# A change to a kernel

A Trainium2 kernel in raw Bass. Each change is traced through the code before it is run; then its result is given, and at the end why.

## The inputs

From the reference program:

~~~python
D_MODEL = 2048
BATCH = 1
SEQ = 512
DEPTH = 1
DEC_BATCH = 8
DEC_SEQ = 4
PAST_LEN = 4096
PAGE_SIZE = 128
D_MIX = D_MODEL
D_POOL = D_MIX // 2
POOL_WINDOWS = (2, 4, 8, 16)
POOL_GROUP = D_POOL // len(POOL_WINDOWS)
MAX_WIN = max(POOL_WINDOWS)
POOL_STATE = MAX_WIN - 1
D_SGU = D_MIX - D_POOL
SGU_HEADS = 8
SGU_HEAD_DIM = D_SGU // SGU_HEADS
CHUNK = 128
D_IN = D_POOL + 2 * D_SGU
MEM_LEN = 256
MEM_HEADS = 4
MEM_HEAD_DIM = D_MODEL // MEM_HEADS
PEER_HEADS = 8
PEER_N_KEYS = 128
PEER_N_EXPERTS = PEER_N_KEYS * PEER_N_KEYS
PEER_QUERY_DIM = 256
PEER_HALF = PEER_QUERY_DIM // 2
PEER_TOPK = 16
PEER_BLOCK = 128
ALPHA = (2.0 * DEPTH) ** 0.25
BETA = (8.0 * DEPTH) ** -0.25
LN_EPS = 1e-5
kernel_name = "hybrid_pool_sgu_peer_mem_decode_step"
_drawn_inputs = setup_inputs
def setup_inputs(seed: int = 0) -> dict:
    key = jax.random.key(seed)
    ks = jax.random.split(key, 32)
    def nrm(k, shape, scale=1.0):
        return jax.random.normal(k, shape, dtype=jnp.float32) * scale
    L, D = DEPTH, D_MODEL
    return {
        'x_prompt': nrm(ks[0], (BATCH, SEQ, D)),
        'x_sample': nrm(ks[1], (DEC_BATCH, DEC_SEQ, D)),
        'mem_prompt': nrm(ks[2], (BATCH, MEM_LEN, D)),
        'cache_pool': nrm(ks[3], (L, DEC_BATCH, POOL_STATE, D_POOL)),
        'cache_mem_k': nrm(ks[4], (L, DEC_BATCH, MEM_LEN, MEM_HEADS, MEM_HEAD_DIM)),
        'cache_mem_v': nrm(ks[5], (L, DEC_BATCH, MEM_LEN, MEM_HEADS, MEM_HEAD_DIM), BETA),
        'w_in': nrm(ks[6], (L, D, D_IN), D ** -0.5),
        'pool_w': nrm(ks[7], (L, len(POOL_WINDOWS), POOL_GROUP, POOL_GROUP), POOL_GROUP ** -0.5),
        'pool_scale': 1.0 + nrm(ks[8], (L, D_POOL), 0.02),
        'sgu_ln_g': 1.0 + nrm(ks[9], (L, D_SGU), 0.02),
        'sgu_ln_b': nrm(ks[10], (L, D_SGU), 0.02),
        'sgu_w': nrm(ks[11], (L, SGU_HEADS, CHUNK, CHUNK), CHUNK ** -0.5),
        'sgu_b': 1.0 + nrm(ks[12], (L, SGU_HEADS, CHUNK), 0.02),
        'w_out': nrm(ks[13], (L, D_MIX, D), BETA * D_MIX ** -0.5),
        'ln1_g': 1.0 + nrm(ks[14], (L, D), 0.02),
        'ln1_b': nrm(ks[15], (L, D), 0.02),
        'w_mq': nrm(ks[16], (L, D, D), D ** -0.5),
        'w_mk': nrm(ks[17], (L, D, D), D ** -0.5),
        'w_mv': nrm(ks[18], (L, D, D), BETA * D ** -0.5),
        'w_mo': nrm(ks[19], (L, D, D), BETA * D ** -0.5),
        'ln2_g': 1.0 + nrm(ks[20], (L, D), 0.02),
        'ln2_b': nrm(ks[21], (L, D), 0.02),
        'peer_wq': nrm(ks[22], (L, D, PEER_HEADS * PEER_QUERY_DIM), D ** -0.5),
        'peer_subkeys': nrm(ks[23], (L, 2, PEER_N_KEYS, PEER_HALF), PEER_HALF ** -0.5),
        'peer_u': nrm(ks[24], (L, PEER_N_EXPERTS, D), D ** -0.5),
        'peer_v': nrm(ks[25], (L, PEER_N_EXPERTS, D), BETA),
        'ln3_g': 1.0 + nrm(ks[26], (L, D), 0.02),
        'ln3_b': nrm(ks[27], (L, D), 0.02),
    }
def setup_inputs(seed=0):
    import zlib
    import numpy as np
    out = dict(_drawn_inputs(seed))
    spreads = {}
    factors = {'sgu_ln_g': 7.86,
     'sgu_ln_b': 8.426,
     'sgu_b': 2.792,
     'ln3_g': 24.166,
     'ln3_b': 23.602,
     'pool_scale': 3.002}
    for name, (base, spread) in spreads.items():
        noise = np.random.default_rng([zlib.crc32(name.encode()), seed]).standard_normal(out[name].shape)
        drawn = base * np.exp(spread * noise) if base else spread * noise
        out[name] = __import__('jax').numpy.asarray(drawn.astype(out[name].dtype))
    for name, factor in factors.items():
        out[name] = (out[name] * factor).astype(out[name].dtype)
    return out
~~~

## The kernel

This version passes the check below. Parts that the changes do not touch are left out, as marked.

~~~python
from contextlib import ExitStack
import concourse.bass as bass
from concourse import mybir
ALU = mybir.AluOpType
ACT = mybir.ActivationFunctionType
AX = mybir.AxisListType
F32 = mybir.dt.float32
FR = mybir.dt.float32r
U32 = mybir.dt.uint32
P = 128
D = 2048
KC = D // P
SEQ = 512
NT = SEQ // P
DB, DS = 8, 4
NS = DB * DS
T = SEQ + NS
HT = T // 2
# ... lines 19 to 23 left out
MEM = 256
# ... lines 25 to 28 left out
NK = 128
S = P
N = SEQ - S
# ... lines 32 to 36 left out
AHEAD = 56
# ... lines 38 to 45 left out
MK0, MV0, V0, U0, A0, WO0, MQ0, MO0, WQ0, NPANEL = 0, 16, 32, 40, 48, 56, 72, 88, 104, 120
BASE = 16512
XB = KC * T * 4
H_HI, H_LO, Y_HI, Y_LO = (BASE + n * XB for n in range(4))
RAW = BASE + 4 * XB
W_HI = RAW + 2 * D * 4
W_LO = W_HI + 2 * D * 4
CST = W_LO + 2 * D * 4
TMP = CST + 2368
TOP = 229344
def program(nc, a, o):
    ctx = ExitStack()
    with ctx:
        def at(name, offset, shape, dt=F32):
            size = 4
            for s in shape[1:]:
                size *= s
            assert offset + size <= TOP, name
            return nc.alloc_sbuf_tensor_at(name, shape, dt, offset=offset)
        def sem(name):
            return ctx.enter_context(nc.semaphore(name))
# ... lines 67 to 82 left out
        inv_n = at("inv_n", CST + 2016, [P, 4, 16])
        cnt = at("cnt", CST + 2272, [P, 16])
        mu = at("mu", TMP, [P, 2, HT])
        rs = at("rs", TMP + 2176, [P, 2, HT])
# ... lines 87 to 93 left out
        pl = ctx.enter_context(nc.psum_tensor("pl", [P, 2, 512], F32))
        k_scr = nc.dram_tensor("k_scr", [KC, P, MEM], F32).ap()
# ... lines 96 to 108 left out
        panel_done = sem("panel_done")
# ... lines 110 to 118 left out
        kt_stored = sem("kt_stored")
        nat_stored = [sem("nat_stored0"), sem("nat_stored1")]
        nsem = {"mu": sem("norm_mu"),
                "mu_out": sem("norm_mu_out"),
                "xc": sem("norm_xc"),
                "sq": sem("norm_sq"),
                "var": sem("norm_var"),
# ... lines 126 to 130 left out
                "used": sem("norm_used")}
        shift_done, shift_out = sem("shift_done"), sem("shift_out")
        part_r = sem("part_r")
        class Norm:
            def __init__(self, k, base, n, slots=2):
                self.k, self.base, self.n, self.slots = k, base, n, slots
            def wait(self, eng, name, count):
                before = self.k if name in ("mu", "mu_out", "veps", "std") else self.base
                if name == "hi":
                    before -= 8 if self.k else 0
                eng.wait_ge(nsem[name], before + count)
        sgu_norm, norm1, norm2 = Norm(0, 0, 8), Norm(1, 8, 16, 3), Norm(2, 24, 16, 3)
        block = ctx.enter_context(nc.Block())
        def pe_panel(pe, u, x_hi, x_lo, first=False, n=T, middle=None):
# ... lines 145 to 157 left out
            last.then_inc(panel_done, 1)
        def act_split(act, u, first=False):
            s = u[1]
            act.wait_ge(raw_in[s], u[2])
            if not first:
                act.wait_ge(panel_done, u[0] - 1)
            nc.scalar.activation(w_hi[:, s], raw[:, s], ACT.Copy).then_inc(hi_ready, 1)
        def act_split_ahead(act, u):
            s = u % 2
            act.wait_ge(raw_in[s], num(u)[2])
            act.wait_ge(panel_done, u - 2 - s)
            nc.scalar.activation(wx_hi[s][:, :, :], raw[:, s], ACT.Copy).then_inc(hi_ready, 1)
        def dve_split_ahead(dve, u):
            s = u % 2
            dve.wait_ge(hi_ready, u + 1)
            nc.vector.tensor_tensor(wx_lo[s][:, :, :], raw[:, s], wx_hi[s][:, :, :].bitcast(F32),
                                    ALU.subtract).then_inc(lo_ready, 1)
        def dve_split(dve, u):
            s = u[1]
            dve.wait_ge(hi_ready, u[0] + 1)
            nc.vector.tensor_tensor(w_lo[:, s], raw[:, s], w_hi[:, s].bitcast(F32),
                                    ALU.subtract).then_inc(lo_ready, 1)
# ... lines 180 to 194 left out
        def act_norm(act, nm, gain, bias, buf, hi_out=None, after=None):
            nm.wait(act, "mu", 1)
            nc.scalar.activation(mu[:, :, :], pl[:, :, 0:HT], ACT.Copy).then_inc(nsem["mu_out"], 1)
            for c in range(nm.n):
                nm.wait(act, "xc", c + 1)
                if c >= 2:
                    nm.wait(act, "var", c - 1)
                nc.scalar.activation(sq[:, c % 2], buf[:, c, :].rearrange("p (b t) -> p b t", b=2),
                                     ACT.Square).then_inc(nsem["sq"], 1)
            act_apply(act, nm, gain, bias, hi_out, after)
        def act_apply(act, nm, gain, bias, hi_out=None, after=None):
            nm.wait(act, "veps", 1)
            nc.scalar.activation(rs[:, :, :], rs[:, :, :], ACT.Sqrt).then_inc(nsem["std"], 1)
            for c in range(nm.n + 1):
                if c < nm.n:
                    nm.wait(act, "yt", c + 1)
                    if c >= nm.slots:
                        nm.wait(act, "used", c - nm.slots + 1)
                    nc.scalar.activation(ya[:, c % nm.slots, :], yt[:, c % 2, :], ACT.Identity,
                                         scale=gain[:, c:c + 1], bias=bias[:, c:c + 1]).then_inc(nsem["ya"], 1)
                if hi_out is not None and c >= 1:
                    nm.wait(act, "ya", c)
                    nc.scalar.activation(hi_out[:, c - 1, :], ya[:, (c - 1) % nm.slots, :], ACT.Copy).then_inc(nsem["hi"], 1)
                if after is not None:
                    after(c)
        def flat(x):
            return x.rearrange("p b t -> p (b t)")
        def dve_norm(dve, nm, buf, lo_out=None, hi=None, after=None):
            nm.wait(dve, "mu_out", 1)
            for c in range(nm.n):
                nc.vector.tensor_tensor(buf[:, c, :], buf[:, c, :], flat(mu[:, :, :]), ALU.subtract).then_inc(nsem["xc"], 1)
            nm.wait(dve, "var", nm.n)
            nc.vector.tensor_scalar(rs[:, :, :], pl[:, :, 0:HT], EPS, None, ALU.add).then_inc(nsem["veps"], 1)
            dve_apply(dve, nm, buf, lo_out, hi, after)
        def dve_apply(dve, nm, buf, lo_out=None, hi=None, after=None, less=False):
            nm.wait(dve, "std", 1)
            nc.vector.reciprocal(rs[:, :, :], rs[:, :, :])
            dve.drain()
            for c in range(nm.n + 2):
# ... lines 234 to 240 stand in the diff
                        .then_inc(nsem["yt"], 1)
                if lo_out is not None and c >= 2:
                    k = c - 2
                    nm.wait(dve, "hi", k + 1)
                    nc.vector.tensor_tensor(lo_out[:, k, :], ya[:, k % nm.slots, :], hi[:, k, :].bitcast(F32),
                                            ALU.subtract).then_inc(nsem["used"], 1)
                if after is not None:
                    after(c)
        def act_shift(act, k):
            act.wait_ge(shift_done, k)
            nc.scalar.activation(mu[:, :, :], pl[:, :, 0:HT], ACT.Copy, scale=float(KC)).then_inc(shift_out, 1)
        def act_square(act, nm, c, slot, buf=r, squares=sq):
            nm.wait(act, "xc", c + 1)
            if not isinstance(c, int) or c >= 2:
                nm.wait(act, "var", c - 1)
            nc.scalar.activation(squares[:, slot], buf[:, bass.ds(c, 1), :].rearrange("p x (b t) -> p (x b) t", b=2),
                                 ACT.Square).then_inc(nsem["sq"], 1)
        def act_summed(act, u0, nm, split):
# ... lines 259 to 265 left out
                elif not isinstance(u[0], int) or c >= 3:
                    act_square(act, nm, c - 1, 1 - u[1])
            pairs(act, u0, KC, body, skip_first=4)
            act_split(act, num(u0 + KC + 1))
            act_square(act, nm, KC - 1, 1)
            act_mean(act, nm)
# ... lines 272 to 288 stand in the diff
        x_raw = at("x_raw", Y_LO, [P, KC, T])
        NG = KC // 4
        def quarter(x, n):
            return x[:, NG * n:NG * (n + 1), :]
        kv_nat = [at("k_nat", TMP, [P, MT, D]), at("v_nat", Y_HI, [P, MT, D])]
        k_t = at("k_t", Y_HI + SH * T * 4, [P, KC, MEM])
        kv_bank = [pt[0][:, :], pt[1][:, :]] + [pp[x][:, y, :] for x in range(2) for y in range(2)] + \
                  [pl[:, y, :] for y in range(2)]
        vt = at("vt", Y_HI, [P, SH, T])
        st = at("st", Y_HI + SH * T * 4, [P, SH, T])
# ... lines 299 to 316 left out
        dp3 = at("dp3", Y_HI, [P, 2, KC, T])[:, :, 6, :]
        dp = [dp0, dp1, dp0, dp3]
        an = at("an", TMP + 20864, [STATE + NS, 2, P])
        cpn = at("cpn", Y_HI + 6 * T * 4, [DB * STATE, D_POOL])
# ... lines 321 to 326 left out
        state_out = sem("state_out")
        wx_hi = [at("wx_hi0", Y_HI + 40960, [P, KC, P], FR), at("wx_hi1", Y_HI + 17408, [P, KC, P], FR)]
        wx_lo = [at("wx_lo0", Y_HI + 49152, [P, KC, P], FR), at("wx_lo1", Y_HI + 25600, [P, KC, P], FR)]
        q2x = at("q2x", Y_HI + 33792, [P, T])
        qt = at("qt", Y_HI, [P, KC, T])
        kv = at("kv", Y_LO, [P, 2, MT, D])
# ... lines 333 to 339 stand in the diff
        vs_lo = at("vs_lo", Y_LO, [P, 2, MT, D], FR)
        pw2 = at("pw2", Y_LO + 32768, [P, MT, AH, 2, NS], FR)
        s_two = at("s_two", TMP + 7328, [2 * NS, 2, 512])
        v_two = at("v_two", Y_LO + 16384, [2 * NS, D])
        fold2 = at("fold2", TMP + 21760, [2 * NS, NS])
        ssm = at("ssm", TMP, [NS, AH, MEM])
# ... lines 346 to 352 left out
        SV_BANK = [pp[1][0:2 * NS, 0], pp[1][0:2 * NS, 1], pl[0:2 * NS, 0], pl[0:2 * NS, 1]]
# ... lines 354 to 362 left out
        kvp_in = sem("kvp_in")
        ps_done, ps_max, ps_exp, ps_p, ps_tr, ps_pt, pv_done, po_hi, po_lo = [sem("att_p%d" % n) for n in range(9)]
        sc = at("sc", Y_HI, [P, 2 * PH, NT + 1, P])
        sc2 = at("sc2", Y_HI + 40960, [P, NT + 1, P])
        sv = at("sv", Y_HI + 43520, [P, PH, 2, NT + 1, TOPK])
        si = at("si", Y_HI + 48640, [P, PH, 2, NT + 1, TOPK], U32)
# ... lines 369 to 393 left out
        ut_hi = at("ut_hi", W_HI, [P, 2, KC, P], FR)
        ut_lo = at("ut_lo", W_LO, [P, 2, KC, P], FR)
        fg = at("fg", TMP + 6400, [P, 2, N])
        fs = at("fs", Y_HI + 49152, [P, 4, N])
        sa = at("sa", TMP + 6400, [P, 4, N])
        g4 = [at("g4_0", Y_HI + 63488, [P, 2 * ND, 4, HALF]), at("g4_1", TMP, [P, 2 * ND, 4, HALF])]
        a4 = [at("a4_0", Y_HI + 57344, [P, 2 * ND, 4, HALF]), at("a4_1", TMP + 12800, [P, 2 * ND, 4, HALF])]
        s_scr = nc.dram_tensor("s_scr", [AHEAD, P, N], F32).ap()
        p_scr = nc.dram_tensor("p_scr", [NK // 4, P, 4, N], F32).ap()
# ... lines 403 to 405 left out
        f_stored = [sem(f"f_stored{s}") for s in range(4)]
        g4_in, pa_stored = [[sem(f"{w}{s}") for s in range(2)] for w in ("g4_in", "pa_stored")]
        s_in = [sem(f"s_in{s}") for s in range(4)]
        def stored(s, n):
            return 16 * n + (8 * AHEAD if s < 2 else 0)
        def gated_count(b):
            return 2 * (b - AHEAD) + 1 if b < 2 * AHEAD else b + 1
        def fours_in(k):
            n, both = k // 2 + 1, AHEAD // 8
            return 96 * min(n, both) + 48 * max(0, n - both)
# ... lines 416 to 422 stand in the diff
        p_in = [sem("p_in0"), sem("p_in1")]
        hi_done, lo_done = sem("hi_done"), sem("lo_done")
        vm_done, vd_done, acc_done = sem("vm_done"), sem("vd_done"), sem("acc_done")
        ACC_BANKS = [[pt[0], pt[1], pp[1][:, 0], pp[1][:, 1], pl[:, 0], pl[:, 1]],
                     [pp[0][:, 0], pp[0][:, 1], pt[0], pt[1], pp[1][:, 0], pp[1][:, 1]]]
# ... lines 428 to 435 left out
        ident_r = at("ident_r", CST + 1024, [P, P], FR)
# ... lines 437 to 443 left out
        rst = at("rst", TMP + 21856, [P, 5, 8])
# ... lines 445 to 448 left out
        gbuf = [at(f"gbuf{n}", Y_HI + 8192 * n, [P, D]) for n in range(NG_BUF)]
# ... lines 450 to 478 left out
        def _(sp):
# ... lines 480 to 490 left out
            for u0, view, c0, n in streams:
# ... lines 492 to 497 left out
                    pairs(sp, u0, n, load, skip_first=6, issued=6)
                elif u0 == MO0:
                    sp.wait_ge(panel_done, MQ0 + 3)
                    for m in range(2 * DB):
                        if m >= 4:
# ... lines 503 to 513 stand in the diff
                        for m in range(MT):
                            if b >= 2:
                                sp.wait_ge(sv_done, MT * (b - 2) + m + 1)
                            sp.dma_start(kv[:, b % 2, m, :],
                                         a["cache_mem_v"][0, b, m * P:(m + 1) * P].rearrange("p h d -> p (h d)"))\
                                .then_inc(v_in[b % 2][m], 16)
                        if b == 1:
                            sp.wait_ge(ks_done, DB * AH)
                            sp.wait_ge(kvp_in, 32)
                            for x in range(2):
                                sp.dma_start(vp[x][:, :], o["v"][0, 0, x * P:(x + 1) * P].rearrange("p h d -> p (h d)"))\
                                    .then_inc(kvp_in, 16)
# ... lines 526 to 541 left out
            def s_store(i, d):
                sp.wait_ge(ge_done, i * 2 + (d + 1))
                sp.dma_start(s_scr[i * 2 + d], fg[:, d, :]).then_inc(f_stored[d], 16)
            def p_store(b):
                sp.wait_ge(gm_done, gated_count(b))
                sp.dma_start(p_scr[b // 4][:, b % 4, :], fs[:, b % 4, :]).then_inc(f_stored[b % 4], 16)
# ... lines 548 to 554 left out
            def p_load(k, x, free=None):
                if free is not None:
                    sp.wait_ge(lo_done, free)
                sp.dma_start(p_f[x][:, :, :], p_scr[k]).then_inc(p_in[x], 16)
# ... lines 559 to 571 left out
            with sp.Fori(1, AHEAD // 2) as i:
                for d in range(2):
                    ahead_body(i, d)
            def steady(j, d):
                b = j * 8 + d if isinstance(j, int) else None
                s, mid = d % 2, b is None
                if mid or AHEAD + 2 <= b < 2 * AHEAD + 2:
                    sp.wait_ge(gm_done, j * 16 + (2 * (d - AHEAD) - 2))
                    sp.dma_start(p_scr[j * 2 + ((d - 2) // 4 - AHEAD // 4)][:, (d - 2) % 4, :], sa[:, (d - 2) % 4, :]).then_inc(pa_stored[s], 16)
# ... lines 581 to 583 left out
                if b == AHEAD:
                    s_store(AHEAD // 2 - 1, 1)
                    for x in range(2):
                        sp.wait_ge(g_stored[x], 16 * ND)
                    for n in range(3):
                        fours_part(0, AHEAD // 4, 0, n)
                    for x in range(2):
                        sp.wait_ge(f_stored[x], 16 * AHEAD // 2)
                    for q in range(2):
                        sp.dma_start(sa[:, q, :], s_scr[q]).then_inc(s_in[q], 16)
# ... lines 594 to 600 stand in the diff
                if mid or AHEAD + 2 <= b < 2 * AHEAD + 2:
                    sp.wait_ge(gm_done, j * 16 + (2 * (d - AHEAD) - 3))
                    sp.dma_start(p_scr[j * 2 + (d - 2) // 4][:, (d - 2) % 4, :], fs[:, (d - 2) % 4, :]).then_inc(f_stored[(d - 2) % 4], 16)
                elif b >= AHEAD + 2:
                    p_store(b - 2)
# ... lines 606 to 608 left out
                if mid or AHEAD < b < 2 * AHEAD - 1:
                    if mid or b >= AHEAD + 3:
                        sp.wait_ge(pa_stored[1 - s], j * 64 + 16 * ((d - 3) // 2 + 1 - AHEAD // 2))
                    sp.dma_start(sa[:, (d + 1) % 4, :], s_scr[j * 8 + (d - AHEAD + 1)]).then_inc(s_in[(d + 1) % 4], 16)
                if d % 4 and (mid or b + 4 < NK):
                    both = mid or b < 2 * AHEAD - 4
                    fours_part((d // 4 + 1) % 2, j * 2 + (d // 4 + 1),
                               j * 2 + (d // 4 + 1 - AHEAD // 4) if both else None, d % 4 - 1)
            for d in range(8):
                steady(AHEAD // 8, d)
            with sp.Fori(AHEAD // 8 + 1, AHEAD // 4 - 1) as j:
                for d in range(8):
                    steady(j, d)
            for b in range(2 * AHEAD - 8, NK):
                steady(b // 8, b % 8)
            sp.wait_ge(t_lo, 2 * NK)
            for d in range(2, 4):
                v_load(0, d, d)
            def v_next(s, j, e):
                v_load(s, j * 8 + e, e % 4, j * 16 + (2 * (s * NK + e) - 7))
# ... lines 629 to 637 stand in the diff
                if more:
# ... lines 639 to 644 stand in the diff
                    value_loads(0, j, x)
            value_loads(0, NK // 8 - 1, 0)
            value_loads(0, NK // 8 - 1, 1, False)
            p_load(0, 0, 2 * NK - 8)
            with sp.Fori(0, NK // 8 - 1) as j:
# ... lines 650 to 666 left out
        def _(pe):
            mm, turn = nc.tensor.matmul, nc.tensor.transpose
            def memory_rows(st, k):
# ... lines 670 to 681 left out
                last.then_inc(panel_done, 1)
# ... lines 683 to 697 left out
            def stats(nm):
                pe.wait_ge(part_r, nm.k * (KC - 2))
                nm.wait(pe, "var", KC - 1)
# ... lines 701 to 704 left out
                nm.wait(pe, "sq", KC)
                for b in range(2):
                    mm(pl[:, b, 0:HT], mean16[:, :], r[:, KC - 1, b * HT:(b + 1) * HT], start=False, stop=True)
                for b in range(2):
                    last = mm(pt[b][:, 0:HT], mean16[:, :], sq[:, 1, b, :], start=False, stop=True)
                    if b == 0:
                        last.then_inc(nsem["mu"], 1)
                last.then_inc(nsem["var"], 1)
# ... lines 713 to 725 left out
            def behind_norm(u0, nm):
                pe.wait_ge(evacuated, u0)
                for k in range(KC):
                    nm.wait(pe, "used", k + 1)
                    for s in range(3):
# ... lines 731 to 740 left out
                        if k == KC - 1:
                            last.then_inc(panel_done, 1)
            def fourth_panel(u0, ks):
# ... lines 744 to 749 left out
                if ks[-1] == KC - 1:
                    last.then_inc(panel_done, 1)
            def summed(u0, n, x_hi, x_lo, buf, nm):
# ... lines 753 to 764 left out
                sums_of(u0 + n - 1, n - 1, stop=True).then_inc(nsem["mu"], 1)
            def variance(nm):
                nm.wait(pe, "mu_out", 1)
                for c in range(nm.n):
                    nm.wait(pe, "sq", c + 1)
# ... lines 770 to 772 left out
                    last.then_inc(nsem["var"], 1)
# ... lines 774 to 780 left out
            for h in range(SH + 1):
                if h < SH:
                    sgu_norm.wait(pe, "ya", h + 1)
# ... lines 784 to 787 left out
                    turn(pt[1][0:NS, 0:P], ya[:, h % 2, SEQ:T], ident[:, :]).then_inc(nsem["used"], 1)
# ... lines 789 to 827 left out
            def out_part(s, ks, first=False, last=False):
# ... lines 829 to 834 left out
                if last:
                    one.then_inc(panel_done, 1)
# ... lines 837 to 865 left out
            pe.wait_ge(evacuated, MO0)
# ... lines 867 to 878 left out
            pe.wait_ge(kvp_in, 32)
# ... lines 880 to 1070 left out
        def _(act):
# ... lines 1072 to 1272 left out
            def rows_hi(i, d, h, used=None):
                act.wait_ge(u_in[d][h], i * 16 + 16)
                if used is not None:
                    act.wait_ge(u_done, used)
                f(ut_hi[:, d, 8 * h:8 * h + 8, :], u_raw[:, d, h * HD:(h + 1) * HD].rearrange("p (c i) -> p c i", c=8),
                  ACT.Copy).then_inc(t_hi, 1)
            def gelu(i, d):
                act.wait_ge(u_done, i * 2 + (d + 1))
                if not (isinstance(i, int) and i == 0):
                    act.wait_ge(f_stored[d], i * 16)
                f(fg[:, d, :], pp[0][:, d, 0:N], ACT.Gelu_apprx_tanh).then_inc(ge_done, 1)
            def column(i, d, gate=None):
                first = isinstance(i, int) and i == 0 and d == 0
                for g in range(4):
                    if g % 2 == 0:
                        if first:
                            act.wait_ge(panel_done, NPANEL)
# ... lines 1290 to 1321 left out
            for x in range(3):
                act.wait_ge(ijt_done, x + 1)
                f(ijt[:, x, :], ijt_bank[x][:, 0:N], ACT.Copy).then_inc(ijt_out, 1)
# ... lines 1325 to 1328 left out
            def gated_gelu(q, d):
                act.wait_ge(u_done, q * 4 + (d + 1))
                if not isinstance(q, int) or q > AHEAD // 4:
                    act.wait_ge(f_stored[d], q * 16 + stored(d, -(AHEAD // 4)))
                f(fs[:, d, :], pp[0][:, d % 2, 0:N], ACT.Gelu_apprx_tanh).then_inc(ge_done, 1)
# ... lines 1334 to 1355 left out
            def v_split(s, j, e):
# ... lines 1357 to 1362 left out
                elif isinstance(j, int) and j == 0 and e < 4:
                    act.wait_ge(vm_done, NK - 4 + min(e, 2) + 1)
                    if e == 3:
                        for t in range(ND):
                            for h in range(2):
                                act.wait_ge(vd_done, 2 * t + h + 1)
                                f(row_part(0, t, h), acc_bank(0, t, h).rearrange("p (c n) -> p c n", n=P), ACT.Copy,
                                  accum_out=rst[:, 2 + t, h:h + 1]).then_inc(acc_done, 1)
# ... lines 1371 to 1373 left out
            def p_split(s, j, e):
                if e % 4 == 0:
                    act.wait_ge(p_in[e // 4], j * 16 + 16 * (s * NK // 8 + 1))
                f(p_hi[:, e % 4, :], p_f[e // 4][:, e % 4, :], ACT.Copy).then_inc(hi_done, 1)
# ... lines 1378 to 1393 left out
            def row_sum(t, src):
                n = src.shape[0]
                f(junk[0:n, :].rearrange("p (c n) -> p c n", n=P), src, ACT.Copy, accum_out=rst[0:n, t, 0:1]).then_inc(ln_act, 1)
            def row_square(t, src):
# ... lines 1398 to 1400 left out
                f(dst, src, ACT.Square, bias=rst[0:n, t, 3:4], accum_out=rst[0:n, t, 4:5]).then_inc(ln_act, 1)
            def row_std(t, n):
                act.wait_ge(ln_dve, DVE_LN[f"var{t}"])
                f(rst[0:n, t, 5:6], rst[0:n, t, 5:6], ACT.Sqrt).then_inc(ln_act, 1)
# ... lines 1405 to 1428 left out
        def _(dve):
# ... lines 1430 to 1436 left out
            dve.drain()
            nc.vector.reciprocal(inv_n[:, :, :], inv_n[:, :, :])
            def mem_lo_out(n):
                dve.wait_ge(rows_h, n + 1)
                tt(quarter(mem_lo, n), quarter(mem_raw, n), quarter(mem_hi, n).bitcast(F32), ALU.subtract).then_inc(rows_l, 1)
            def x_lo_out(n):
                dve.wait_ge(rows_h, n + 5)
                tt(quarter(h_lo, n), quarter(x_raw, n), quarter(h_hi, n).bitcast(F32), ALU.subtract).then_inc(rows_l, 1)
# ... lines 1445 to 1454 left out
            def gate_of_head(c):
                if 1 <= c <= SH:
                    h = c - 1
                    sgu_norm.wait(dve, "used", c)
# ... lines 1459 to 1473 left out
            def u_use(u, c):
# ... lines 1475 to 1478 left out
                tt(yf[:, u[1], :], ug[:, u[1], :], st[:, c, :], ALU.mult).then_inc(y_ready, 1)
                dve.wait_ge(ysp_hi, c + 1)
                tt(y_lo[:, c + SH, :], yf[:, u[1], :], y_hi[:, c + SH, :].bitcast(F32), ALU.subtract).then_inc(ysp_lo, 1)
            dve.drain()
            pairs(dve, U0, 8, u_use, skip_first=2)
            def mixed_lo(g):
                for c in range(2):
# ... lines 1486 to 1488 left out
                    tt(y_lo[:, 2 * g + c, :], yp[:, c, :], y_hi[:, 2 * g + c, :].bitcast(F32), ALU.subtract)\
                        .then_inc(pp_lo, 1)
            dve_split(dve, num(A0 + 1))
            for g, w in enumerate(WINDOWS):
# ... lines 1493 to 1501 left out
                while step < w:
# ... lines 1503 to 1506 left out
                    dve.drain()
                    src, srcs, step, n = dst, dsts, 2 * step, n + 1
                for c in range(2):
                    stt(d_g[:, c, SEQ:T].rearrange("p (b s) -> p b s", b=DB), srcs[:, c, :, 16:20], 1.0 / w,
                        es[:, c, :, 16:20], ALU.mult, ALU.subtract)
                stt(d_g[:, :, 16:SEQ], src[:, :, 32:], 1.0 / w, ep[:, :, 32:], ALU.mult, ALU.subtract)
                tt(d_g[:, :, 0:16], src[:, :, 16:32], inv_n[:, g:g + 1, :].to_broadcast([P, 2, 16]), ALU.mult)
                dve.drain()
                tt(d_g[:, :, 0:16], d_g[:, :, 0:16], ep[:, :, 16:32], ALU.subtract).then_inc(d_ready, 1)
            mixed_lo(3)
# ... lines 1517 to 1525 stand in the diff
                if isinstance(u[0], int) and c == 1:
                    dve.wait_ge(shift_out, nm.k)
                    dve_less_shift(nm, 0)
                if not isinstance(u[0], int) or c >= 1:
                    dve_less_shift(nm, c)
            def residual_norm(u0, nm):
# ... lines 1532 to 1535 left out
                dve_apply(dve, nm, r, h_lo, h_hi, less=True,
                          after=lambda c: dve_split_ahead(dve, u0 + KC + 3) if c == 11 else None)
            dve.drain()
            residual_norm(WO0, norm1)
            pairs(dve, MQ0, 14, lambda u, c: split_next(u), skip_first=4, issued=3)
            split_next(num(MQ0 + 14))
            def query_window(b):
                if b >= 2:
                    dve.wait_ge(ks_done, AH * (b - 1))
                    nc.vector.memset(qs[:, b % 2, :, :, DS * (b - 2):DS * (b - 1)].bitcast(F32), 0.0)
                q_b = qt[:, :, SEQ + DS * b:SEQ + DS * (b + 1)]
                copy(qs[:, b % 2, :, 0, DS * b:DS * (b + 1)], q_b)
                dve.drain()
                tt(qs[:, b % 2, :, 1, DS * b:DS * (b + 1)], q_b, qs[:, b % 2, :, 0, DS * b:DS * (b + 1)].bitcast(F32),
                   ALU.subtract).then_inc(window_ready, 1)
            dve.wait_ge(pool_made, 6)
            tt(fold2[:, :], ident[0:2 * NS, 0:NS], ident[0:2 * NS, NS:2 * NS], ALU.add)
            dve.wait_ge(evacuated, MO0)
# ... lines 1554 to 1565 left out
            dve.drain()
            ts(smx[:, 1, :], smx[:, 0, :], -ASCALE, None, ALU.mult).then_inc(ss_max, 1)
            def sample_norm():
                dve.wait_ge(ss_exp, AH)
                nc.vector.reciprocal(smx[:, 3, :], smx[:, 2, :])
                dve.drain()
                tt(ssm[:, :, :], ssm[:, :, :], smx[:, 3, :].rearrange("p (h m) -> p h m", m=1).to_broadcast([NS, AH, MEM]),
                   ALU.mult).then_inc(ss_p, 1)
            def prob_window(u):
# ... lines 1575 to 1580 left out
                dve.drain()
                tt(pw2[:, m, :, 1, DS * b:DS * (b + 1)], p_b, pw2[:, m, :, 0, DS * b:DS * (b + 1)].bitcast(F32),
                   ALU.subtract).then_inc(window_ready, 1)
            def value_lo(u):
                dve.wait_ge(vs_h, u + 1)
                b, m = u // MT, u % MT
                tt(vs_lo[:, b % 2, m, :], kv[:, b % 2, m, :], vs_hi[:, m, :].bitcast(F32), ALU.subtract).then_inc(vs_l, 1)
            def prompt_max(n):
# ... lines 1589 to 1592 left out
                dve.drain()
                ts(pst[:, n % 2, 1, :], pst[:, n % 2, 0, :], -ASCALE, None, ALU.mult).then_inc(ps_max, 1)
            def prompt_norm(n):
                dve.wait_ge(ps_exp, 2 * (n + 1))
                nc.vector.reciprocal(pst[:, n % 2, 3, :], pst[:, n % 2, 2, :])
                dve.drain()
                tt(pr[n % 2][:, :, :], pr[n % 2][:, :, :],
                   pst[:, n % 2, 3, :].rearrange("p (x m) -> p x m", m=1).to_broadcast([P, 2, MEM]), ALU.mult).then_inc(ps_p, 1)
# ... lines 1601 to 1617 left out
            copy(v_two[:, HD:D].rearrange("p (x n) -> p x n", x=2), pl[0:2 * NS, :, :]).then_inc(two_ready, 1)
            for c in range(KC):
                dve.wait_ge(po_hi, c + 1)
                tt(y_lo[:, c, 0:SEQ], pl[:, c % 2, :], y_hi[:, c, 0:SEQ].bitcast(F32), ALU.subtract).then_inc(po_lo, 1)
                if c == 10:
                    dve_split(dve, num(MO0))
                if c == 1:
                    dve.wait_ge(so_hi, 1)
                    tt(y_lo[:, :, SEQ:T], pp[1][:, 1, :].rearrange("p (c t) -> p c t", c=KC), y_hi[:, :, SEQ:T].bitcast(F32),
                       ALU.subtract).then_inc(so_lo, 1)
# ... lines 1628 to 1630 left out
            def top16(vals, spare, best, where, between=lambda: None):
                for t in range(NT1):
                    mx(best[:, t, 0:8], vals[:, t, :])
                dve.drain()
# ... lines 1635 to 1639 left out
                dve.drain()
# ... lines 1641 to 1643 left out
                dve.drain()
# ... lines 1645 to 1648 left out
            def pick(h):
# ... lines 1650 to 1653 left out
                dve.drain()
                nc.vector.tensor_single_scalar(ab_u[:, 0], fi[:, :, :], 4, ALU.logical_shift_right)
                nc.vector.tensor_single_scalar(ab_u[:, 1], fi[:, :, :], 15, ALU.bitwise_and)
                dve.drain()
                copy(ab_f[:, :], ab_u[:, :]).then_inc(fin_ready, 1)
                next_rows()
                dve.drain()
# ... lines 1661 to 1667 left out
            def half_list(c, between=lambda: None):
# ... lines 1669 to 1671 left out
                dve.drain()
                copy(sif[:, h, p], si[:, h, p]).then_inc(sif_ready, 1)
            def rows_lo(i, d, h):
                dve.wait_ge(t_hi, i * 4 + (2 * d + h + 1))
                tt(ut_lo[:, d, 8 * h:8 * h + 8, :], u_raw[:, d, h * HD:(h + 1) * HD].rearrange("p (c i) -> p c i", c=8),
                   ut_hi[:, d, 8 * h:8 * h + 8, :].bitcast(F32), ALU.subtract).then_inc(t_lo, 1)
# ... lines 1678 to 1700 left out
            dve.drain()
            gw4 = gw[:, :, :].rearrange("p t (h k) -> p (t h) k", k=TOPK)
            copy(sums[:, 0, :], gw4[:, :, 0:1].rearrange("p n k -> p (n k)"))
            dve.drain()
# ... lines 1705 to 1709 left out
            for w in (8, 4, 2):
                dve.drain()
                tt(eq4[:, :, :, 0:w], eq4[:, :, :, 0:w], eq4[:, :, :, w:2 * w], ALU.add)
            dve.drain()
# ... lines 1714 to 1717 left out
            dve.drain()
            nc.vector.reciprocal(sums[:, 1, :], sums[:, 0, :])
            dve.drain()
# ... lines 1721 to 1723 left out
            dve.drain()
# ... lines 1725 to 1727 left out
            stt(est[:, :], ij[0:NS, 0, NT, :], float(NK), ij[0:NS, 1, NT, :], ALU.mult, ALU.add).then_inc(gw_ready, 1)
            copy(sums[:, 0, 0:1], sums[:, 1, 0:1]).then_inc(gw_ready, 1)
            dve.wait_ge(ijt_out, 3)
            def one_hot(n):
# ... lines 1732 to 1739 left out
                dve.drain()
                tt(oh[:, s, 1, :, :], oh[:, s, 1, :, :], of(2), ALU.mult).then_inc(oh_ready, 1)
# ... lines 1742 to 1749 left out
            def step():
                n = done[0]
                done[0] += 1
                if n == V_S:
# ... lines 1754 to 1757 left out
                    dve.drain()
                elif n == V_0:
# ... lines 1760 to 1762 left out
                    dve.drain()
# ... lines 1764 to 1773 left out
            def gated(b):
# ... lines 1775 to 1778 left out
                tt(by_half, by_half, g4[k % 2][:, :, b % 4, :], ALU.mult).then_inc(gm_done, 1)
            def ahead_gated(q):
# ... lines 1781 to 1784 left out
                tt(by_half, by_half, a4[k % 2][:, :, q % 4, :], ALU.mult).then_inc(gm_done, 1)
            def v_split(m):
                dve.wait_ge(hi_done, 2 * m + 1)
                tt(v_lo[:, m % 4, :], v_raw[:, m % 4, :], v_hi[:, m % 4, :].bitcast(F32), ALU.subtract).then_inc(lo_done, 1)
            def p_split(m):
                dve.wait_ge(hi_done, 2 * m + 2)
                tt(p_lo[:, m % 4, :], p_f[m // 4 % 2][:, m % 4, :], p_hi[:, m % 4, :].bitcast(F32), ALU.subtract).then_inc(lo_done, 1)
# ... lines 1792 to 1814 left out
            def mean_of(t, n):
                dve.wait_ge(ln_act, ACT_LN[f"sum{t}"])
                x = rst[0:n, t]
                if t >= 2:
                    stt(x[:, 0:1], x[:, 0:1], x[:, 1:2], x[:, 2:3], ALU.add, ALU.add)
                    dve.drain()
                ts(x[:, 3:4], x[:, 0:1], -1.0 / D, None, ALU.mult).then_inc(ln_dve, 1)
            def var_of(t, n):
                dve.wait_ge(ln_act, ACT_LN[f"sq{t}"])
                ts(rst[0:n, t, 5:6], rst[0:n, t, 4:5], 1.0 / D, EPS, ALU.mult, ALU.add).then_inc(ln_dve, 1)
# ... lines 1825 to 1829 left out
            def row_bias(t, n, x, bias, out=None):
                dve.drain()
                stt(x if out is None else out, x, rst[0:n, t, 6:7], bias, ALU.mult, ALU.add).then_inc(row_ready, 1)
# ... lines 1833 to 1859 left out
            for m in range(2, 2 * NK):
                if m == NK + 5:
                    dve.wait_ge(acc_done, 2 * ND)
                    tt(rst[:, 2:5, 0:1], rst[:, 2:5, 0:1], rst[:, 2:5, 1:2], ALU.add)
                    dve.drain()
                v_split(m)
                p_split(m)
                if m == 4:
                    dve.wait_ge(u_done, NK)
                    ts(ident[:, :], ident[:, :], ALPHA, None, ALU.mult).then_inc(r_ready, 1)
# ... lines 1870 to 1891 left out
        def _(pool):
# ... lines 1893 to 1911 left out
            for k in range(2):
                pool.wait_ge(evacuated, 16 * (k + 1))
                pool.dma_start(o["kv"[k]][0, 0].rearrange("(m p) h d -> p m (h d)", p=P), kv_nat[k][:, :, :])\
                    .then_inc(nat_stored[k], 16)
# ... lines 1916 to 1920 left out
            pool.dma_start(k_scr.rearrange("c p m -> p c m"), k_t[:, :, :]).then_inc(kt_stored, 16)
# ... lines 1922 to 1957 left out
            def chunk_sums(nm):
                for c in range(1, KC - 1):
                    nm.wait(pool, "xc", c + 1)
                    if c >= 2:
                        pool.wait_ge(part_r, (nm.k - 1) * (KC - 2) + c - 1)
                    g.tensor_tensor(sum_r, r[:, 0, :] if c == 1 else sum_r, r[:, c, :], ALU.add).then_inc(part_r, 1)
                    nm.wait(pool, "sq", c + 1)
                    if c >= 2:
                        nm.wait(pool, "var", c)
# ... lines 1967 to 1973 stand in the diff
            pool.wait_ge(panel_done, WQ0)
            pool.dma_start(sub_t[:, :, :], a["subkeys_t"]).then_inc(pw_in, 16)
            g.memset(sc[:, 0:6, NT, :], 0.0).then_inc(iota_ready, 1)
            pool.wait_ge(sc_done, 3)
            g.memset(sc[:, 6:, NT, :], 0.0).then_inc(iota_ready, 1)
            norm2.wait(pool, "used", KC)
# ... lines 1980 to 1989 left out
            def picks(h):
                pool.wait_ge(eq_ready, h + 1)
                step(g.tensor_tensor(eq4, eq4, sif[:, h].rearrange("p x t (k y) -> p (x t) k y", k=1)
                                     .to_broadcast([P, 2 * NT1, TOPK, TOPK]), ALU.mult))
# ... lines 1994 to 2040 left out
            pool.wait_ge(kt_stored, 16)
            for k in range(2):
                pool.wait_ge(nat_stored[k], 16)
# ... lines 2044 to 2076 left out
~~~

## The check

Each version is built for the chip and then run in the instruction-level simulator with its race detector on. The run must end, and the outputs must be finite and agree with the reference within bounds. A version can fail by a data race, a semaphore race, a deadlock, NaN or inf, wrong values, a read of memory that it has not written, or a refusal by the build. The simulator fills memory that was never written with NaN and refuses most reads of bytes that still belong to an earlier tile.

## Change 1, to the kernel above

~~~diff
--- before.py
+++ after.py
@@ -234,7 +234,7 @@
                 if c < nm.n:
                     if c >= 2:
                         nm.wait(dve, "ya", c - 1)
-                    if less:
+                    if less and c >= 2:
                         nc.vector.tensor_tensor(buf[:, c, :], buf[:, c, :], flat(mu[:, :, :]), ALU.subtract)
                         dve.drain()
                     nc.vector.tensor_tensor(yt[:, c % 2, :], buf[:, c, :], flat(rs[:, :, :]), ALU.mult)\
@@ -272,17 +272,20 @@
             act_split_ahead(act, u0 + KC + 2)
         def act_mean(act, nm):
             nm.wait(act, "mu", 1)
-            nc.scalar.activation(mu[:, :, :], pl[:, :, 0:HT], ACT.Copy).then_inc(nsem["mu_out"], 1)
+            nc.scalar.activation(rs[:, :, :], pl[:, :, 0:HT], ACT.Square).then_inc(nsem["mu_out"], 1)
+            nc.scalar.activation(rst[0:1, 0, 0:1], inv_n[0:1, 0, 0:1], ACT.Sqrt)
         def dve_less_shift(nm, c, buf=r):
             nc.vector.tensor_tensor(buf[:, c, :], buf[:, c, :], flat(mu[:, :, :]), ALU.subtract).then_inc(nsem["xc"], 1)
         def dve_variance(dve, nm):
+            nm.wait(dve, "mu", 1)
+            nc.vector.tensor_copy(mu[:, :, :], pl[:, :, 0:HT])
+            nm.wait(dve, "var", KC)
             nm.wait(dve, "mu_out", 1)
-            nm.wait(dve, "var", KC)
-            nc.vector.tensor_tensor(rs[:, :, :], mu[:, :, :], mu[:, :, :], ALU.mult)
-            dve.drain()
             for b in range(2):
                 last = nc.vector.scalar_tensor_tensor(rs[:, b, :], pt[b][:, 0:HT], EPS, rs[:, b, :], ALU.add, ALU.subtract)
             last.then_inc(nsem["veps"], 1)
+            for c in range(2):
+                nc.vector.tensor_tensor(r[:, c, :], r[:, c, :], flat(mu[:, :, :]), ALU.subtract)
         mem_hi = at("mem_hi", Y_HI, [P, KC, MEM], FR)
         mem_lo = at("mem_lo", Y_HI + KC * MEM * 4, [P, KC, MEM], FR)
         mem_raw = at("mem_raw", H_LO, [P, KC, MEM])
@@ -333,7 +336,7 @@
         ckt = at("ckt", Y_LO, [P, 4, 2, 4, MEM])
         kr_hi = [at(f"kr_hi{n}", (RAW, RAW + 8192, W_HI + 8192)[n], [P, 4, MEM], FR) for n in range(3)]
         kr_lo = [at(f"kr_lo{n}", (RAW, RAW + 8192, W_HI + 8192)[n] + 4096, [P, 4, MEM], FR) for n in range(3)]
-        qs = at("qs", W_LO + 8192, [P, 2, KC, 2, NS], FR)
+        qs = at("qs", TMP + 11424, [P, 2, KC, 2, NS], FR)
         ktp = [at("ktp0", W_HI, [P, KC // 2, MEM]), at("ktp1", W_LO, [P, KC // 2, MEM])]
         vp = [at("vp0", W_HI + 8192, [P, D]), at("vp1", W_LO + 8192, [P, D])]
         vs_hi = at("vs_hi", RAW, [P, 2, D], FR)
@@ -416,7 +419,7 @@
         v_raw = at("v_raw", RAW, [P, 4, HD])
         v_hi = at("v_hi", W_HI, [P, 4, HD], FR)
         v_lo = at("v_lo", W_LO, [P, 4, HD], FR)
-        p_f = [at("p_f0", Y_HI + 57344, [P, 4, N]), at("p_f1", Y_HI + 49152, [P, 4, N])]
+        p_f = [at("p_f0", Y_HI + 57344, [P, 4, N]), at("p_f1", TMP + 6400, [P, 4, N])]
         p_hi = at("p_hi", Y_HI + 63488, [P, 4, N], FR)
         p_lo = at("p_lo", TMP + 12800, [P, 4, N], FR)
         val_in = [sem(f"val_in{s}") for s in range(4)]
@@ -503,11 +506,10 @@
                             sp.wait_ge(kr_d, 2 * (m - 3))
                         sp.dma_start(ckt[:, m % 4].rearrange("p h c m -> p (h c m)"), a["cache_kt"][m // 2, m % 2])\
                             .then_inc(ckt_in[m % 4], 16)
-                        if m == 5:
-                            sp.wait_ge(kt_stored, 16)
-                            sp.wait_ge(nat_stored[1], 16)
-                            for x in range(2):
-                                sp.dma_start(ktp[x][:, :, :], k_scr[8 * x:8 * x + 8].rearrange("c p m -> p c m")).then_inc(kvp_in, 16)
+                    sp.wait_ge(kt_stored, 16)
+                    sp.wait_ge(nat_stored[1], 16)
+                    for x in range(2):
+                        sp.dma_start(ktp[x][:, :, :], k_scr[8 * x:8 * x + 8].rearrange("c p m -> p c m")).then_inc(kvp_in, 16)
                     for b in range(DB):
                         if b < 2:
                             sp.wait_ge(kr_d, AH * (DB - 1 + b))
@@ -594,7 +596,8 @@
                 if b == NK - 2:
                     for x in range(2):
                         sp.wait_ge(pa_stored[x], 16 * AHEAD // 2)
-                    p_load(0, 0)
+                    for x in range(2):
+                        p_load(x, x)
                     sp.wait_ge(t_lo, 2 * (NK - 1))
                     for n in range(2):
                         v_load(0, n, n)
@@ -629,9 +632,6 @@
             for d in range(2):
                 p_store(NK - 2 + d)
                 v_next(0, 0, 4 + d)
-            for s in range(4):
-                sp.wait_ge(f_stored[s], stored(s, (NK - AHEAD) // 4))
-            p_load(1, 1)
             def value_loads(s, j, x, more=True):
                 for d in range(4):
                     v_next(s, j, 4 * x + d)
@@ -639,6 +639,8 @@
                     p_load(j * 2 + (x + 1), 1 - x, j * 16 + (2 * (s * NK + 4 * x)))
             for d in range(6, 8):
                 v_next(0, 0, d)
+            for s in range(4):
+                sp.wait_ge(f_stored[s], stored(s, (NK - AHEAD) // 4))
             p_load(2, 0, 8)
             with sp.Fori(1, NK // 8 - 1) as j:
                 for x in range(2):
@@ -1517,9 +1519,9 @@
             def residual(nm, u, c):
                 if not (isinstance(u[0], int) and u[0] == WO0):
                     split_next(u)
-                dve.wait_ge(panel_done, u[0] + 1)
                 tt(yt[:, u[1], :], h_hi[:, c, :].bitcast(F32), h_lo[:, c, :].bitcast(F32), ALU.add)
                 dve.drain()
+                dve.wait_ge(panel_done, u[0] + 1)
                 stt(r[:, c, :].rearrange("p (b t) -> p b t", b=2), yt[:, u[1], :].rearrange("p (b t) -> p b t", b=2),
                     ALPHA, pp[u[1]][:, :, 0:HT], ALU.mult, ALU.add).then_inc(evacuated, 1)
                 dve.drain()
@@ -1967,7 +1969,7 @@
                     g.tensor_tensor(sum_sq, flat(sq[:, 0]) if c == 1 else sum_sq, flat(sq[:, c % 2]), ALU.add)\
                         .then_inc(nsem["var"], 2 if c == 1 else 1)
             chunk_sums(norm1)
-            pool.wait_ge(panel_done, MO0)
+            norm1.wait(pool, "used", KC)
             g.memset(qs[:, :, :, :, :].bitcast(F32), 0.0).then_inc(pool_made, 1)
             g.memset(pw2[:, :, :, :, :].bitcast(F32), 0.0).then_inc(pool_made, 1)
             chunk_sums(norm2)
~~~

### Trace

1. Hunks in diff order.
 - `dve_apply`: the mean subtraction now runs only for c >= 2.
 - `act_mean`: ACT writes `rs` = Square of `pl` in place of a copy to `mu`, then a dummy Sqrt into `rst[0:1,0,0:1]`.
 - `dve_variance`: DVE itself copies `pl` to `mu`, waits `var` and `mu_out`, then subtracts `mu` from `r` chunks 0 and 1.
 - `qs` moves to TMP+11424; `p_f1` moves to TMP+6400.
 - SP: the `ktp` loads move behind the m loop; `p_load(1, 1)` moves up to b == NK-2; the `f_stored` waits move down before `p_load(2, 0, 8)`.
 - `residual`: the `panel_done` wait moves below the `yt` add.
 - Pool: the memsets of `qs` and `pw2` wait for norm1 `used` KC instead of `panel_done` MO0.

2. `dve_apply`, arithmetic. Chunks 0 and 1 are subtracted in `dve_variance`, chunks 2 to 15 in the loop, so each is centred once. Between the early subtraction and `yt = buf * rs` stand `nc.vector.reciprocal` and `dve.drain()`, so `r` is settled. The variance formula is pt + EPS - mean², and `rs` now holds mean² from ACT; `mu_out` is waited before the two `scalar_tensor_tensor`. The values are right if the accesses are ordered.

3. Who else touches `r` chunks 0 and 1 then? Pool sums and ACT squares read them. PE raises `mu` after `part_r` and `nm.wait(pe, "sq", KC)`, and DVE has also waited `var` KC. Both readers are finished.

4. PSUM in the new mean path. PE: `last.then_inc(nsem["mu"], 1)` on the first `pt` matmul, after the `pl` matmuls. ACT: `nm.wait(act, "mu", 1)`, then it reads `pl[:, :, 0:HT]`. DVE: `nm.wait(dve, "mu", 1)`, then `tensor_copy(mu, pl[:, :, 0:HT])`. Both wait on the same increment and read the same two banks, all four quadrants. Does anything separate them? DVE's `mu_out` wait comes after its copy, and ACT does not wait on DVE. In the old code ACT alone read `pl` here. The Trainium skill's PSUM page counts ScalarE and VectorE reads of one bank and quadrant at once as a collision, reads against reads included. Nothing orders the pair, so the two reads may meet on the chip. Whether the simulator's detector counts read against read is not shown.

5. Same-engine order on `mu`. `tensor_copy(mu)` has no increment and no `drain()` behind it. Then come waits on `var` (PE and Pool) and `mu_out` (ACT), neither of which depends on the copy; then two `scalar_tensor_tensor` that touch `rs` and `pt` only; then `tensor_tensor(r[:, 0], r[:, 0], flat(mu))`, which reads the copied bytes. The skill's VectorE page says its pipeline flush does not make a same-engine read after write safe, though one intervening DVE op removed the stale read in the measurements. So the silicon value is probably right, but no semaphore or drain orders write and read. Printed DVE code elsewhere puts a `dve.drain()` at such a dependency: after the reciprocal, after the `yt` add, after `rst` sums. The removed `dve.drain()` stood in exactly this function. A detector of unordered accesses has this pair on every schedule.

6. Later `mu` reads at c >= 2 come behind the reciprocal's drain, so they are ordered. ACT's next write of `mu` is `act_shift` for norm2, far behind norm1's consumers.

7. `rs` is written earlier than before, at `mu` rather than after `var`. Under the name `rs` its previous readers are the prior norm's multiplies, finished through `ya`; other buffers, such as `ssm` before norm2, use the same bytes in between and are not traced here. DVE reads it only after `mu_out`. ACT's later Sqrt waits `veps`. Likely ordered.

8. Dummy Sqrt: ACT may read SBUF `inv_n` and write SBUF `rst`; `inv_n` was written by DVE long before. `rst` starts at TMP+21856; `fold2` covers TMP+21760 to 21888 and `an` TMP+20864 to 21888, so partition 0 overlaps both. `fold2` is written after norm1's apply, behind ACT's `std`; in norm2, PE's use precedes `mu`. The store of `an` and its `an_out` wait are left out.

9. `qs`: 2·16·2·32·4 = 8192 bytes, TMP+11424 to 19616, starting where `s_two` ends (7328 + 4096 = 11424). TMP is 207296, so the end is 226912, under 229344. The memset waits `used` of norm1, 8 + 16 = 24; that means all `ya` reads by the DVE subtraction, and the ACT `hi` reads before it, are done. DVE waits `pool_made` 6 before filling. The exact places of `yt`, `ya` and other attention buffers are left out.

10. `pw2` lies at Y_LO+32768 to 34816. `ckt` and `kv` end at Y_LO+32768, and `wx_lo0` ends at Y_LO+22528. `y_lo`'s WO0 readers in PE finished before norm1's mean. The earlier memset meets none of them.

11. `ktp`: the load moves behind `kr_d` 24. If PE waited `kvp_in` before the sample scores this would lock; those twelve lines are left out. The prompt values wait `ks_done` and then `kvp_in` 32, a sequence the move leaves satisfiable when scores precede the wait.

12. `residual`: the `yt` add reads only `h_hi` and `h_lo`; the PSUM read in `stt` still follows `panel_done` u+1. At MO0 DVE has already waited all `po_hi`, which PE produces after the reads of `qs` and `s_two`. The reuse of `yt` bytes closes there.

13. `p_f1` at TMP+6400 to 12544 is `sa`'s space. At b = 126 SP waits `pa_stored[x]` >= 448, 28 stores each, so `sa` is drained and p_scr groups 0 to 13 are written; groups 0 and 1 are what is loaded. `g4_1` and `a4_1` lie outside if their halves are 64 wide. The `f_stored` waits still precede every load of groups from 14 on, and no reader of `fs` space is passed over. `v_next(0, 0, 6)` needs `lo_done` 5, reachable with `p_in0` loaded.

14. Weighing. Most moves close on printed waits. The mean path does not: `mu` is written and read by DVE with neither drain nor semaphore between, certain on every schedule, and ACT and DVE read `pl` together, possible on most. The values would likely be right in order, and the detector may accept the two intervening operations, which leaves some room for a pass. The forecast is an unordered access reported in `dve_variance` at norm1.

Verdict before the run: it fails with a data race (chance of passing: 32 in 100).

### Result

The version failed with a data race.

~~~text
PsumBankConflict: PSUM bank conflict (core 0): Activation READ(pl) and the earlier DVE READ(pl) both use PSUM bank 6, partitions 0-31, and nothing orders them: the earlier instruction is DVE instruction #250 and engine Activation is only synchronized with DVE instructions through #248.
Prior Instruction I-12931 : DVE TensorCopy wait:S[norm_mu]>=2 out=[dt.float32@mu_67_set:[[544, 128], [1, 544]]] in=[dt.float32@pl_set:[[1024, 128], [512, 2], [1, 272]]] 
Current Instruction I-10355 : ACT Activation wait:S[norm_mu]>=2 out=[dt.float32@rs_68_set:[[544, 128], [1, 544]]] in=[dt.float32@pl_set:[[1024, 128], [512, 2], [1, 272]], 0, 1, 0] func=ActivationFunctionType.Square  update:S[norm_mu_out]++1
~~~

## Trying a fix

Step 4 found it: Activation's Square and DVE's `TensorCopy` (#250) both wait `norm_mu` >= 2 and read `pl` bank 6; Activation knows DVE only through #248. DVE must take `mu_out` before copying. The unordered `mu` reuse of step 5 gets a drain.

~~~diff
--- before.py
+++ after.py
@@ -279,7 +279,8 @@
         def dve_variance(dve, nm):
             nm.wait(dve, "mu", 1)
+            nm.wait(dve, "mu_out", 1)
             nc.vector.tensor_copy(mu[:, :, :], pl[:, :, 0:HT])
+            dve.drain()
             nm.wait(dve, "var", KC)
-            nm.wait(dve, "mu_out", 1)
             for b in range(2):
                 last = nc.vector.scalar_tensor_tensor(rs[:, b, :], pt[b][:, 0:HT], EPS, rs[:, b, :], ALU.add, ALU.subtract)
~~~

`mu_out` is raised when the Square has finished reading `pl`, so the copy comes after it in both norms. ACT needs only PE's `mu` for that increment, so no cycle arises, and no count changes. The drain settles `mu` before chunks 0 and 1 use it. What remains is what the first stop hid: the dummy Sqrt's byte in `rst`, the moved `qs` and `p_f1`, and the later `ktp` load, which rest partly on left-out lines. Chance of passing: 77 in 100.

The patched version passed the check.

The pass confirms that taking `mu_out` before `tensor_copy` clears the reported pair; the patched version was not run on a chip. It cures the fault and keeps the whole change, giving up only the overlap of copy and Square. No run tested the `drain()` alone. "DVE must take `mu_out`" is too strong: ACT waiting for the copy would also order them. The dummy Sqrt's "byte" is a four-byte element. No other printed place needs mending.

## Why change 1 failed

The deciding rule is on the Trainium skill's PSUM page: ScalarE and VectorE collide on one bank and quadrant, reads against reads included. A shared wait on the producer, PE, orders neither reader behind the other.

Before the change ACT alone read `pl` here, and DVE took the mean from `mu` in SBUF after `mu_out`.

On a chip, overlapping reads raise `PSUM_COLLISION` and mostly return wrong data, by that page's measurements. Both engines leave the same wait, so overlap is likely.

The trace in hindsight. Step 4 holds the real cause, complete with the read-against-read rule. Step 14 then ranks another pair first: `mu` as "certain on every schedule" and the `pl` reads as "possible on most". Whether the reads meet in time varies, but the missing order is there on every schedule, and that is what the checker reported.

The result settles step 4's doubt: two reads count. Step 5's pair, `mu` copied and later read on DVE without a drain, was not named. The patched version adds a drain there together with the moved wait, so whether the checker would refuse the pair remains untested.

Steps 8, 9 and 11 lean on left-out lines and largely say so. Step 12's "which PE produces", of `po_hi`, is wrong: that wait guards DVE's read of `y_hi` in SBUF, and PE cannot write SBUF. The increments of `po_hi` are left out, so step 12's order behind the reads of `qs` and `s_two` rests on unprinted lines. The pass of the patched version bears out the moves of `qs`, `p_f1` and `ktp` as far as the check reaches.

To carry over. When a change gives a second engine its own read of a PSUM result, check that a wait orders the two readers; a shared wait on the producer does not, and reads of one bank and quadrant collide too.
